# A change to a kernel

A Trainium2 kernel in Tile. Each change is traced through the code before it is run; then its result is given, and at the end why.

## The inputs

From the reference program:

~~~python
D_MODEL = 2048
BATCH = 1
SEQ = 256
DEPTH = 1
N_BRANCH = 4
BRANCH_WIDTH = D_MODEL // 4
LRU_WIDTH = BRANCH_WIDTH
LRU_BLOCKS = 8
LRU_BLOCK_DIM = LRU_WIDTH // LRU_BLOCKS
LRU_CONV = 4
LRU_C = 8.0
POOL_WIDTH = BRANCH_WIDTH
POOL_WINDOWS = (2, 4, 8, 16)
POOL_GROUPS = 4
POOL_GROUP_DIM = POOL_WIDTH // POOL_GROUPS
SCONV_WIDTH = BRANCH_WIDTH
SCONV_K = 3
ATTN_HEADS = 8
HEAD_DIM = BRANCH_WIDTH // ATTN_HEADS
ATTN_WIDTH = ATTN_HEADS * HEAD_DIM
Q_BLOCK = 128
D_FF = 4 * D_MODEL
EPS = 1e-6
IN_SIZES = (LRU_WIDTH, POOL_WIDTH, 3 * SCONV_WIDTH, 3 * ATTN_WIDTH, ATTN_HEADS, N_BRANCH * D_MODEL)
N_IN = sum(IN_SIZES)
HEAD_DIM_2 = 128
DIL_GROUPS = ((128, 1), (512, 4), (2048, 16))
HEADS_PER_DIL_GROUP = 4
N_HEADS_A = HEADS_PER_DIL_GROUP * len(DIL_GROUPS)
N_HEADS_B = 4
WIDTH_A = N_HEADS_A * HEAD_DIM_2
WIDTH_B = N_HEADS_B * HEAD_DIM_2
A_OUT = HEADS_PER_DIL_GROUP * HEAD_DIM_2
D_IN = 3 * WIDTH_A + 3 * WIDTH_B + 2 * D_MODEL
D_FF_2 = 5632
CONV_WIDTH = 3
def setup_inputs(seed=0):
    out = dict(first_inputs(seed))
    for name, value in second_inputs(seed + 1).items():
        if name != "x":
            out[name + "_2"] = value
    return out
def setup_inputs(seed=0):
    import zlib
    import numpy as np
    out = dict(_drawn_inputs(seed))
    spreads = {}
    factors = {'lru_br': 40.266, 'lru_bi': 28.859, 'q_norm_g': 4.137, 'k_norm_g': 4.253, 'conv_b_2': 8.0}
    for name, (base, spread) in spreads.items():
        noise = np.random.default_rng([zlib.crc32(name.encode()), seed]).standard_normal(out[name].shape)
        drawn = base * np.exp(spread * noise) if base else spread * noise
        out[name] = __import__('jax').numpy.asarray(drawn.astype(out[name].dtype))
    for name, factor in factors.items():
        out[name] = (out[name] * factor).astype(out[name].dtype)
    return out
~~~

## The kernel

This version passes the check below. Parts that the changes do not touch are left out, as marked.

~~~python
import math
from contextlib import ExitStack
import numpy as np
import concourse.bass as bass
import concourse.tile as tile
from concourse import mybir
from concourse._compat import with_exitstack
F32 = mybir.dt.float32
F32R = mybir.dt.float32r
AF = mybir.ActivationFunctionType
ALU = mybir.AluOpType
P = 128
SEQ = 256
D = 2048
NT = D // P
EPS = 1e-6
NEG = -1e30
FF1 = 8192
FF2 = 5632
C1 = [8] * 8
C2 = [8, 8, 8, 8, 6, 6]
HD2 = 128
SCALE2 = 1.0 / math.sqrt(HD2)
NRAW = 3
NHI = 7
NLO = 6
NGRAN = 54
WIDTH = 2
def _units(w, gk, nb):
    k, n = w.shape
    a = w.reshape(k // (gk * P), gk, P, n // (nb * P), nb * P)
    return np.ascontiguousarray(a.transpose(3, 0, 2, 1, 4)).reshape(-1, P, gk * nb * P)
def _chunk_units(w, chunks):
    outs, o = [], 0
    for c in chunks:
        outs.append(_units(w[o:o + c * P], c, 2).reshape(-1))
        o += c * P
    return np.concatenate(outs)
def _chan(v):
    return np.asarray(v).reshape(-1, P).T
VEC = {}
def _vec_layout():
    o = 0
    for name, n in (
        ("norm_mix_g", 16), ("norm_mlp_g", 16), ("lru_w", 16), ("lru_b", 4), ("lru_br", 4),
        ("lru_bi", 4), ("lru_lam", 4), ("pool_scale", 4), ("sconv_w", 12), ("q_g", 1), ("k_g", 1),
        ("forget_b", 1), ("g_mix_pre_2", 16), ("g_mix_post_2", 16), ("g_ffn_pre_2", 16),
        ("g_ffn_post_2", 16), ("conv_w_2", 264), ("conv_b_2", 88),
    ):
        VEC[name] = (o, n)
        o += n
    return o
NVEC = _vec_layout()
def _pack(inp):
    i = {k: np.asarray(v) for k, v in inp.items()}
    a = {}
    def acts(x):
        t = x.reshape(SEQ, -1).T
        return np.ascontiguousarray(t.reshape(-1, P, SEQ).transpose(1, 0, 2)).reshape(P, -1)
# ... lines 60 to 92 left out
    def head(m, h):
        return m[:, h * P:(h + 1) * P]
# ... lines 95 to 107 left out
    up = i["w_up_2"][0]
    up = np.stack([up[:, :FF2].reshape(D, 44, P), up[:, FF2:].reshape(D, 44, P)], 2).reshape(D, -1)
# ... lines 110 to 113 left out
    vec = np.zeros((P, NVEC), np.float32)
    def put(name, m):
        o, n = VEC[name]
        vec[:, o:o + n] = m
# ... lines 118 to 126 left out
    put("q_g", np.tile(i["q_norm_g"][0], 2)[:, None])
    put("k_g", np.tile(i["k_norm_g"][0], 2)[:, None])
# ... lines 129 to 160 left out
    def tri384(m):
        return np.concatenate([m[:P, :P], m[P:, :]], 1)
# ... lines 163 to 181 left out
class Group:
    def __init__(self, kind, nb, units, hl, evac, need=None, pair=False):
        self.kind, self.nb, self.units, self.hl, self.evac = kind, nb, units, hl, evac
        self.need, self.pair = need, pair
        self.nkt = sum(k for _, k in units)
class Unit:
    def __init__(self, ap, width):
        self.ap, self.width = ap, width
class Slot:
    def __init__(self, g, u, k0, nk, gk0):
        self.g, self.u, self.k0, self.nk, self.gk0 = g, u, k0, nk, gk0
        self.first = self.last = False
class Builder:
    def __init__(self, tc, ctx, a, out):
        self.tc, self.nc, self.a, self.out = tc, tc.nc, a, out
        pool = lambda name, **kw: ctx.enter_context(tc.tile_pool(name=name, **kw))
        self.cp = pool("cp", bufs=1)
        self.wp = pool("wp", bufs=1)
        self.gp = pool("gp", bufs=1)
        self.tp = pool("tp", bufs=1)
        self.pp = pool("pp", bufs=1, space=bass.MemoryType.PSUM)
        self.side, self.late = [], []
        self.n = 0
    def gran(self, shape=(P, 2, SEQ), dt=F32):
        self.n += 1
        return self.gp.tile(list(shape), dt, name=f"g{self.n}", tag="g", bufs=NGRAN)
    def tmp(self, shape=(P, 2, SEQ), dt=F32, tag="t", bufs=3):
        self.n += 1
        return self.tp.tile(list(shape), dt, name=f"t{self.n}", tag=tag, bufs=bufs)
    def small(self, n=2):
        self.n += 1
        return self.tp.tile([P, n], F32, name=f"s{self.n}", tag="s", bufs=24)
    def ps(self):
        self.n += 1
        return self.pp.tile([P, 512], F32, name=f"m{self.n}", tag="m", bufs=4)
    def load(self, src):
        t = self.gran(src.shape)
        self.nc.sync.dma_start(t, src)
        return t
    def vec(self, name, j=0):
        o, n = VEC[name]
        return self.vecs[:, o + j:o + j + 1]
# ... lines 224 to 248 left out
    def run(self, groups):
        nc = self.nc
        slots, units = self.slots(groups)
        st = {"dma": 0, "hi": 0, "lo": 0}
        def dma():
            if st["dma"] == len(units):
                return
            u = units[st["dma"]]
            st["dma"] += 1
            self.n += 1
            u.t = self.wp.tile([P, u.width], F32, name=f"wr{self.n}", tag="raw", bufs=NRAW)
            nc.sync.dma_start(u.t, u.ap)
        def hi():
            if st["hi"] == len(slots):
                return
            s = slots[st["hi"]]
            st["hi"] += 1
            w = s.g.nb * P
            s.src = s.u.t[:, s.k0 * w:(s.k0 + s.nk) * w]
            self.n += 1
            s.hi = self.wp.tile([P, s.nk * w], F32R, name=f"wh{self.n}", tag="hi", bufs=NHI)
            nc.scalar.copy(s.hi, s.src)
        def lo():
            if st["lo"] == len(slots):
                return
            s = slots[st["lo"]]
            st["lo"] += 1
            w = s.g.nb * P
            self.n += 1
            s.lo = self.wp.tile([P, s.nk * w], F32R, name=f"wl{self.n}", tag="lo", bufs=NLO)
            nc.vector.tensor_tensor(s.lo, s.src, s.hi, op=ALU.subtract)
            if s.u.last is s:
                dma()
        self.prologue(dma)
        while st["dma"] < NRAW:
            dma()
        hi()
        for i in range(NHI - 1):
            if st["hi"] < NHI - 1:
                hi()
            if st["lo"] < NLO - 1:
                lo()
            self.pump()
        ended = []
        for s in slots:
            g = s.g
            while len(g.hl) < s.gk0 + s.nk or (s.first and g.need and not g.need()):
                assert self.late or self.side
                self.pump()
            if s.first:
                self.n += 1
                g.ps = self.pp.tile([P, 2, 512], F32, name=f"mm{self.n}", tag="mm", bufs=2)
            self.matmuls(s)
            new = [e for e in (x.evac(x.ps) for x in ended) if self.step(e)]
            self.pump()
            hi()
            lo()
            self.late += [e for e in new if self.step(e)]
            ended = [g] if s.last else []
        self.late += [e.evac(e.ps) for e in ended]
        while self.late or self.side:
            self.pump()
    def matmuls(self, s):
        nc, g, hi, lo = self.nc, s.g, s.hi, s.lo
        w = g.nb * P
        for j in range(s.nk):
            kt = s.gk0 + j
            x = g.hl[kt]
            first, last = kt == 0, kt == g.nkt - 1
            if g.kind == "as":
                for t in range(2):
                    xh, xl = x[:, t * P:(t + 1) * P], x[:, SEQ + t * P:SEQ + (t + 1) * P]
                    o = g.ps[:, t, :]
                    nc.tensor.matmul(o, xh, hi[:, j * w:(j + 1) * w], start=first, stop=False)
                    nc.tensor.matmul(o, xh, lo[:, j * w:(j + 1) * w], start=False, stop=False)
                    nc.tensor.matmul(o, xl, hi[:, j * w:(j + 1) * w], start=False, stop=last)
                continue
            for b in range(g.nb):
                o = g.ps[:, b, :]
                h = hi[:, j * w + b * P:j * w + (b + 1) * P]
                l = lo[:, j * w + b * P:j * w + (b + 1) * P]
                if g.kind == "fold":
                    o = o[:, 0:SEQ]
                    nc.tensor.matmul(o, h, x[:, 0:SEQ], start=first, stop=False)
                    nc.tensor.matmul(o, h, x[:, SEQ:], start=False, stop=False)
                    nc.tensor.matmul(o, l, x[:, 0:SEQ], start=False, stop=last)
                else:
                    nc.tensor.matmul(o, h, x, start=first, stop=False)
                    nc.tensor.matmul(o[:, SEQ:], l, x[:, 0:SEQ], start=False, stop=last)
    def step(self, g):
        try:
            next(g)
            return True
        except StopIteration:
            return False
    def pump(self):
        self.late = [g for g in self.late if self.step(g)]
        head = self.side[:WIDTH]
        keep = [g for g in head if self.step(g)]
        self.side = keep + self.side[len(head):]
    def split_act(self, hl, src, scale=None):
        nc = self.nc
        if scale is None:
            nc.scalar.copy(hl[:, 0:SEQ], src)
            nc.vector.tensor_tensor(hl[:, SEQ:], src, hl[:, 0:SEQ], op=ALU.subtract)
        else:
            nc.scalar.activation(hl[:, 0:SEQ], src, AF.Copy, scale=scale)
            nc.vector.scalar_tensor_tensor(hl[:, SEQ:], src, scale, hl[:, 0:SEQ], op0=ALU.mult, op1=ALU.subtract)
    def split_to(self, lst, srcs):
        nc = self.nc
        hls = []
        for src, g in srcs:
            hl = self.hl_tile()
            if g is None:
                nc.scalar.copy(hl[:, 0:SEQ], src)
            else:
                nc.scalar.activation(hl[:, 0:SEQ], src, AF.Copy, scale=g)
            hls.append(hl)
        yield
        for (src, g), hl in zip(srcs, hls):
            if g is None:
                nc.vector.tensor_tensor(hl[:, SEQ:], src, hl[:, 0:SEQ], op=ALU.subtract)
            else:
                nc.vector.scalar_tensor_tensor(hl[:, SEQ:], src, g, hl[:, 0:SEQ], op0=ALU.mult, op1=ALU.subtract)
            lst.append(hl)
    def hl_tile(self):
        return self.gran((P, 2 * SEQ), F32R)
    def sum_ps(self, ps, dst, nb=2):
        nc = self.nc
        t = self.tmp()
        nc.scalar.copy(t[:, 0:nb], ps[:, 0:nb, SEQ:])
        yield
        nc.vector.tensor_tensor(dst, ps[:, 0:nb, 0:SEQ], t[:, 0:nb], op=ALU.add)
    def add_ps(self, ps, acc):
        nc = self.nc
        t = self.tmp()
        nc.scalar.copy(t, ps[:, :, SEQ:])
        yield
        nc.vector.tensor_tensor(acc, acc, t, op=ALU.add)
        nc.vector.tensor_tensor(acc, acc, ps[:, :, 0:SEQ], op=ALU.add)
    def sq_acc(self, st, src):
        nc = self.nc
        t = self.gran() if st.get("acc") is None else self.tmp()
        nc.scalar.activation(t, src, AF.Square)
        yield
        if st.get("acc") is None:
            st["acc"] = t
        else:
            nc.vector.tensor_tensor(st["acc"], st["acc"], t, op=ALU.add)
    def rstd(self, st):
        nc = self.nc
        acc = st["acc"]
        ps = self.ps()
        for t in range(2):
            for h in range(2):
                nc.tensor.matmul(ps[:, 2 * t:2 * t + 2], acc[:, h, t * P:(t + 1) * P], self.ones[:, 0:2],
                                 start=h == 0, stop=h == 1)
        v, y, u = self.small(), self.small(), self.small()
        nc.vector.tensor_scalar(v, ps[:, 0:4:2], 1.0 / D, EPS, op0=ALU.mult, op1=ALU.add)
        nc.scalar.activation(u, v, AF.Sqrt)
        nc.vector.reciprocal(y, u)
        self.newton(y, v, u)
        st["tok"] = y
        yield
        b = self.gran((P, 2, P))
        for t in range(2):
            nc.vector.tensor_scalar(b[:, t], self.ones, y[:, t:t + 1], None, op0=ALU.mult)
        ps2 = self.ps()
        for t in range(2):
            nc.tensor.matmul(ps2[:, t * P:(t + 1) * P], b[:, t], self.ident, start=True, stop=True)
        row = self.gran()
        nc.scalar.copy(row[:, 0], ps2[:, 0:SEQ])
        nc.scalar.copy(row[:, 1], ps2[:, 0:SEQ])
        st["row"] = row
        yield
    def newton(self, y, v, u):
        nc = self.nc
        nc.vector.tensor_tensor(u, y, y, op=ALU.mult)
        nc.vector.tensor_tensor(u, u, v, op=ALU.mult)
        nc.vector.tensor_scalar(u, u, -0.5, 1.5, op0=ALU.mult, op1=ALU.add)
        nc.vector.tensor_tensor(y, y, u, op=ALU.mult)
    def prologue(self, dma):
        nc, a = self.nc, self.a
        self.vecs = self.cp.tile([P, NVEC], F32, name="vecs")
        nc.sync.dma_start(self.vecs, a["vec"])
        x = [self.gran() for _ in range(8)]
        ax = a["x"].rearrange("p (t n s) -> p t n s", n=2, s=SEQ)
        def loadx(q):
            for t in range(2 * q, 2 * q + 2):
                nc.sync.dma_start(x[t], ax[:, t])
        loadx(0)
        dma()
        base = self.cp.tile([P, a["c_base"].shape[1]], F32, name="base")
        nc.sync.dma_start(base, a["c_base"])
        loadx(1)
        loadx(2)
        dma()
        loadx(3)
        self.ident = base[:, 0:P]
        self.ones = base[:, P:2 * P]
        self.inv = base[:, 2 * P:2 * P + 16]
        self.selw = base[:, 2 * P + 16:2 * P + 160]
        self.hmask = base[:, 2 * P + 160:2 * P + 168]
        self.st1 = {}
        def prep():
            for t in range(8):
                for j in range(2):
                    hl = self.hl_tile()
                    self.split_act(hl, x[t][:, j], self.vec("norm_mix_g", 2 * t + j))
                    self.xn1.append(hl)
                yield
            for t in range(8):
                yield from self.sq_acc(self.st1, x[t])
            yield from self.rstd(self.st1)
            x.clear()
        self.side.append(prep())
    def normed(self, st, ps, dst, nb=2):
        yield from self.sum_ps(ps, dst, nb)
        while "row" not in st:
            yield
        self.nc.vector.tensor_tensor(dst, dst, st["row"][:, 0:nb], op=ALU.mult)
    def block1(self):
        nc, a = self.nc, self.a
        G = []
        self.xn1 = xn = []
        st = None
# ... lines 475 to 477 left out
        done = {"n": 0}
        def side(gen):
            def wrapped():
                yield from gen
                done["n"] += 1
            self.side.append(wrapped())
        def proj(lst, starts):
            def evac(ps):
                t = self.gran()
                yield from self.normed(self.st1, ps, t)
                lst.append(t)
                for n, fn in starts:
                    if len(lst) == n:
                        side(fn())
            return evac
        def evac_f(ps):
            t = self.gran()
            self.selt = [self.load(a["c_selt"][:, i * 512:(i + 1) * 512]) for i in range(2)]
            self.caus = self.load(a["c_caus"])
            yield from self.normed(self.st1, ps, t[:, 0:1], 1)
            f.append(t)
            side(self.attn1(qk, f, v))
        def evac_v(ps):
            while "tok" not in self.st1:
                yield
            for t in range(2):
                o = self.gran((P, 512))
                nc.scalar.activation(o, ps[:, t], AF.Copy, scale=self.st1["tok"][:, t:t + 1])
                v.append(o)
            self.wlru = [self.load(a["w_lru"][:, i * 512:(i + 1) * 512]) for i in range(2)]
            self.wpool = self.load(a["w_pool"])
        def us(ap, per, nk):
            return [[(ap[g * per + j], nk) for j in range(per)] for g in range(ap.shape[0] // per)]
        lru = lambda: self.lru(xs)
        starts = [(2, lru)] + [(3 + g // 2, (lambda g=g: self.pool(xs, g, g + 1))) for g in (1, 3)]
        starts = [(2, lru), (3, lambda: self.pool(xs, 0)), (4, lambda: self.pool(xs, 1))]
        starts += [(7, lambda: self.sconv(xs, 0)), (10, lambda: self.sconv(xs, 1))]
        for u in us(a["w_v"], 4, 4):
            G.append(Group("as", 4, u, xn, evac_v))
        for u in us(a["w_qk"], 2, 8):
            G.append(Group("ws", 2, u, xn, proj(qk, [])))
        for u in us(a["w_f"], 1, 16):
            G.append(Group("ws", 1, u, xn, evac_f))
        for u in us(a["w_xs"], 2, 8):
            G.append(Group("ws", 2, u, xn, proj(xs, starts)))
        gate = {}
        self.merged = merged = []
        macc = {}
        def evac_gate(j, k):
            def evac(ps):
                t = self.gran()
                yield from self.normed(self.st1, ps, t)
                gate[j, k] = t
            return evac
        def evac_branch(j, k):
            def evac(ps):
                g = gate.pop((j, k))
                nc.scalar.activation(g, g, AF.Sigmoid)
                yield
                if k == 0:
                    macc[j] = self.gran()
                    nc.vector.tensor_tensor(macc[j], ps[:, :, 0:SEQ], g, op=ALU.mult)
                else:
                    nc.vector.tensor_tensor(g, ps[:, :, 0:SEQ], g, op=ALU.mult)
                    nc.vector.tensor_tensor(macc[j], macc[j], g, op=ALU.add)
                if k == 0 and j >= 6:
                    ax = a["x"].rearrange("p (t n s) -> p t n s", n=2, s=SEQ)
                    for q in range(4 * j - 24, 4 * j - 20):
                        self.x[q] = self.load(ax[:, q])
                if k == 3:
                    yield
                    m = macc.pop(j)
                    yield from self.split_to(merged, [(m[:, b], None) for b in range(2)])
            return evac
        NSIDE = 6
        gu, bu = us(a["w_gate"], 2, 8), us(a["w_branch"], 1, 4)
        AHEAD = 2
# ... lines 555 to 565 left out
        def evac_out(t):
            def evac(ps):
                yield from self.add_ps(ps, self.x[t])
                yield
                yield from self.split_to(u1, [(self.x[t][:, b], self.vec("norm_mlp_g", 2 * t + b)) for b in range(2)])
                yield from self.sq_acc(self.st2, self.x[t])
                if t == 7:
                    self.side.append(self.rstd(self.st2))
            return evac
        for t, u in enumerate(us(a["w_out"], 2, 8)):
            G.append(Group("ws", 2, u, merged, evac_out(t)))
        hid = [[] for _ in C1]
        self.st3 = {}
        self.xn2 = []
        def evac_up(c):
            def evac(ps):
                s, h = self.tmp(tag="v", bufs=4), self.tmp(tag="v", bufs=4)
                yield from self.normed(self.st2, ps, s)
                nc.vector.scalar_tensor_tensor(h, s, 0.0, s, op0=ALU.max, op1=ALU.mult)
                yield
                yield from self.split_to(hid[c], [(h[:, b], None) for b in range(2)])
            return evac
        def evac_down(c, t):
            def evac(ps):
                yield from self.add_ps(ps, self.x[t])
                if c == len(C1) - 1:
                    yield
                    yield from self.split_to(self.xn2, [(self.x[t][:, b], self.vec("g_mix_pre_2", 2 * t + b)) for b in range(2)])
                    yield from self.sq_acc(self.st3, self.x[t])
                    if t == 7:
                        self.side.append(self.rstd(self.st3))
            return evac
        up = us(a["w_up"], 2, 8)
# ... lines 599 to 606 left out
        ui = 0
# ... lines 608 to 616 left out
    def lru(self, xs):
# ... lines 618 to 631 left out
        us = []
# ... lines 633 to 685 left out
        xs[0] = xs[1] = None
    def emit_y(self, k, t, src, scale=None):
        hl = self.hl_tile()
        self.split_act(hl, src, scale)
        self.y[k][t] = hl
    def pool(self, xs, half):
        nc = self.nc
        x = xs[2 + half]
        for j in range(2):
            g = 2 * half + j
            src = x[:, j]
            s = None
            for d in range(g + 1):
                k = 1 << d
                n = self.gran((P, SEQ))
                nc.vector.tensor_tensor(n[:, k:], src[:, k:], src[:, :SEQ - k], op=ALU.add)
                nc.vector.tensor_copy(n[:, 0:k], src[:, 0:k])
                src = n
                if d % 2:
                    yield
            win = 2 << g
            pl = self.tmp((P, SEQ), tag="h", bufs=3)
            nc.vector.scalar_tensor_tensor(pl, src, 1.0 / win, x[:, j], op0=ALU.mult, op1=ALU.subtract)
            e = self.small(16)
            nc.vector.tensor_tensor(e[:, 0:win - 1], src[:, 0:win - 1], self.inv[:, 0:win - 1], op=ALU.mult)
            nc.vector.tensor_tensor(pl[:, 0:win - 1], e[:, 0:win - 1], x[:, j, 0:win - 1], op=ALU.subtract)
            yield
            ps = self.ps()
            nc.tensor.matmul(ps[:, 0:SEQ], self.wpool[:, g * P:(g + 1) * P], pl, start=True, stop=True)
            yield
            self.emit_y(1, g, ps[:, 0:SEQ], self.vec("pool_scale", g))
            yield
        xs[2 + half] = None
    def sconv(self, xs, half):
        nc = self.nc
        a, b, c = xs[4 + 3 * half], xs[5 + 3 * half], xs[6 + 3 * half]
        flat = [a[:, 0], a[:, 1], b[:, 0], b[:, 1], c[:, 0], c[:, 1]]
        for j in range(2):
            t = 2 * half + j
            gb, gc, xc = flat[3 * j:3 * j + 3]
            v = self.tmp((P, SEQ), tag="h", bufs=3)
            o = self.gran((P, SEQ))
            nc.vector.tensor_tensor(v, gc, xc, op=ALU.mult)
            nc.vector.tensor_scalar(o, v, self.vec("sconv_w", 8 + t), None, op0=ALU.mult)
            yield
            for k in (1, 2):
                nc.vector.scalar_tensor_tensor(o[:, k:], v[:, :SEQ - k], self.vec("sconv_w", (2 - k) * 4 + t),
                                               o[:, k:], op0=ALU.mult, op1=ALU.add)
            nc.vector.tensor_tensor(o, o, gb, op=ALU.mult)
            yield
            self.emit_y(2, t, o)
            yield
        for q in range(3):
            xs[4 + 3 * half + q] = None
    def attn1(self, qk, f, v):
        nc = self.nc
        H = 8
# ... lines 743 to 756 left out
        L, X = lx[:, 0], lx[:, 1]
# ... lines 758 to 761 left out
        yield
        ps = self.ps()
        for t in range(4):
            sq = self.tmp()
            nc.scalar.activation(sq, qk[t], AF.Square)
            for j in range(2):
                i = 2 * t + j
                c0 = 16 - 2 * i
                nc.tensor.matmul(ps[:, 0:SEQ], self.selw[:, c0:c0 + P], sq[:, j], start=i == 0, stop=i == 7)
            yield
        vv, r = self.gran(), self.gran()
# ... lines 773 to 791 left out
        for t in range(4):
# ... lines 793 to 795 left out
            for hh in range(2):
# ... lines 797 to 808 left out
                S = self.ps()
# ... lines 810 to 834 left out
        for i, (lo, hi) in enumerate(((0, P), (P, 384))):
# ... lines 836 to 840 left out
        for i, (lo, hi) in enumerate(((0, P), (P, 384))):
            nc.scalar.activation(e[:, lo:hi], e[:, lo:hi], AF.Exp, bias=ng[:, i:i + 1], accum_out=sm[:, i:i + 1])
        return e, sm
    def rowscale(self, e, r):
        for i, (lo, hi) in enumerate(((0, P), (P, 384))):
            self.nc.vector.tensor_scalar(e[:, lo:hi], e[:, lo:hi], r[:, i:i + 1], None, op0=ALU.mult)
    def transp(self, e):
        nc = self.nc
        ps = self.ps()
        for i in range(3):
            nc.tensor.transpose(ps[:, i * P:(i + 1) * P], e[:, i * P:(i + 1) * P], self.ident)
        yield
        pt = self.gran((P, 384))
        nc.vector.tensor_copy(pt, ps[:, 0:384])
        yield
        return pt
    def pv(self, y, v, pt, first, last):
        nc = self.nc
        nc.tensor.matmul(y[:, 0:SEQ], v[:, 0], pt[:, 0:SEQ], start=first, stop=False)
        nc.tensor.matmul(y[:, P:SEQ], v[:, 1], pt[:, SEQ:384], start=False, stop=last)
    def block2(self):
        nc, a = self.nc, self.a
        G = []
        xn, st = self.xn2, self.st3
        self.y2 = [[None] * 4, [None] * 4]
        v, cur, bms = [], [], {}
        done = {"n": 0}
        def side(gen):
            def wrapped():
                yield from gen
                done["n"] += 1
            self.side.append(wrapped())
        def us(ap, per, nk):
            return [[(ap[g * per + j], nk) for j in range(per)] for g in range(ap.shape[0] // per)]
        def evac_v(ps):
            while "tok" not in st:
                yield
            if not v:
                self.stick_c = [self.load(a["c_stick"][:, 0:512]), self.load(a["c_stick"][:, 512:640])]
            for t in range(2):
                o = self.gran((P, 512))
                nc.scalar.activation(o, ps[:, t], AF.Copy, scale=st["tok"][:, t:t + 1])
                v.append(o)
        def evac_qk(i):
            def evac(ps):
                t = self.gran()
                yield from self.normed(st, ps, t)
                cur.append(t)
                if i < 4:
                    side(self.stick(i, t, v))
                    cur.clear()
                    return
                s = (i - 4) // 3
                if len(cur) == 1:
                    bms[s] = [self.load(a["c_bm"][4 * g + s]) for g in range(3)]
                if len(cur) == 3:
                    side(self.dil(s, list(cur), v, bms.pop(s)))
                    cur.clear()
            return evac
# ... lines 900 to 910 left out
        def evac_gate(j, k):
            def evac(ps):
                t = self.gran()
                yield from self.normed(st, ps, t)
                gate[j, k] = t
            return evac
        def evac_branch(j, k):
            def evac(ps):
                g = gate.pop((j, k))
                nc.scalar.activation(g, g, AF.Sigmoid)
                yield
                if k == 0:
                    macc[j] = self.gran()
                    nc.vector.tensor_tensor(macc[j], ps[:, :, 0:SEQ], g, op=ALU.mult)
                else:
                    nc.vector.tensor_tensor(g, ps[:, :, 0:SEQ], g, op=ALU.mult)
                    m = macc.pop(j)
                    nc.vector.tensor_tensor(m, m, g, op=ALU.add)
                    yield
                    yield from self.split_to(merged, [(m[:, b], None) for b in range(2)])
            return evac
        AHEAD = 4
# ... lines 933 to 941 left out
        mix = [None] * 8
        raw = {}
        def load_p(t, lst):
            if t == 4:
                raw["p"] = self.load(a["p"].rearrange("p (n s) -> p n s", n=2))
            if t == 6:
                yield from self.split_to(lst, [(raw["p"][:, b], None) for b in range(2)])
        st4, st5, st6 = {}, {}, {}
        u2, ph = [], []
        e = [None] * 8
        def post(src, sta, gname, then):
            yield from self.rstd(sta)
            for t in range(8):
                row = sta["row"]
                nc.vector.tensor_tensor(src[t], src[t], row, op=ALU.mult)
                for b in range(2):
                    nc.vector.scalar_tensor_tensor(self.x[t][:, b], src[t][:, b], self.vec(gname, 2 * t + b),
                                                   self.x[t][:, b], op0=ALU.mult, op1=ALU.add)
                yield
                yield from then(t)
        def then_ffn(t):
            yield from self.split_to(u2, [(self.x[t][:, b], self.vec("g_ffn_pre_2", 2 * t + b)) for b in range(2)])
        def mixpost():
            yield from post(mix, st4, "g_mix_post_2", then_ffn)
            mix.clear()
            for t in range(8):
                yield from self.sq_acc(st5, self.x[t])
            yield from self.rstd(st5)
        def evac_out(t):
            def evac(ps):
                mix[t] = self.gran()
                yield from self.sum_ps(ps, mix[t])
                yield
                yield from self.sq_acc(st4, mix[t])
                yield from load_p(t, pt)
                if t == 7:
                    self.side.append(mixpost())
            return evac
        for t, u in enumerate(us(a["w2_out"], 2, 8)):
            G.append(Group("ws", 2, u, merged, evac_out(t)))
        pt, pt2 = [], []
        def evac_ple(t):
            def evac(ps):
                e[t] = self.gran()
                yield from self.sum_ps(ps, e[t])
            return evac
        pu = us(a["w2_ple"], 1, 2)
        for t in range(4):
            G.append(Group("ws", 2, pu[t], pt, evac_ple(t)))
        hid = [[] for _ in C2]
        f = [None] * 8
        def evac_up(c, i):
            def evac(ps):
                s, v2 = self.tmp(tag="v", bufs=4), self.tmp(tag="v", bufs=4)
                yield from self.normed(st5, ps, s)
                yield
                w = lambda b, k: self.vec("conv_w_2", (2 * i + b) * 3 + k)
                for b in range(2):
                    nc.scalar.activation(v2[:, b], s[:, b], AF.Identity, scale=w(b, 2),
                                         bias=self.vec("conv_b_2", 2 * i + b))
                yield
                for b in range(2):
                    for k in (1, 2):
                        nc.vector.scalar_tensor_tensor(v2[:, b, k:], s[:, b, :SEQ - k], w(b, 2 - k), v2[:, b, k:],
                                                       op0=ALU.mult, op1=ALU.add)
                gt, val = v2[:, 0], v2[:, 1]
                yield
                t = self.tmp((P, SEQ), tag="h", bufs=3)
                nc.scalar.activation(t, gt, AF.Square)
                yield
                nc.vector.tensor_scalar(t, t, 0.044715, 1.0, op0=ALU.mult, op1=ALU.add)
                nc.vector.tensor_tensor(t, t, gt, op=ALU.mult)
                nc.vector.tensor_tensor(val, val, gt, op=ALU.mult)
                yield
                nc.scalar.activation(t, t, AF.Sigmoid, scale=2.0 * math.sqrt(2.0 / math.pi))
                yield
                nc.vector.tensor_tensor(t, t, val, op=ALU.mult)
                yield
                yield from self.split_to(hid[c], [(t, None)])
            return evac
        def then_ple(t):
            yield from self.split_to(ph, [(self.x[t][:, b], None) for b in range(2)])
        def ffnpost():
            yield from post(f, st6, "g_ffn_post_2", then_ple)
            f.clear()
        def evac_down(c, t):
            def evac(ps):
                if c == 0:
                    f[t] = self.gran()
                    yield from self.sum_ps(ps, f[t])
                else:
                    yield from self.add_ps(ps, f[t])
                if c == len(C2) - 1:
                    yield
                    yield from self.sq_acc(st6, f[t])
                    yield from load_p(t, pt2)
                    if t == 7:
                        self.side.append(ffnpost())
            return evac
        up = us(a["w2_up"], 2, 8)
        downs, o = [], 0
        for c, n in enumerate(C2):
            row = []
            for t in range(8):
                el = P * n * 256
                row.append([(a["w2_down"][o:o + el].rearrange("(p e) -> p e", p=P), n)])
                o += el
            downs.append(row)
        ui = 0
        for c in range(len(C2) + 1):
            if c < len(C2):
                for _ in range(C2[c]):
                    G.append(Group("ws", 2, up[ui], u2, evac_up(c, ui)))
                    ui += 1
            if c > 0:
                for t in range(8):
                    G.append(Group("ws", 2, downs[c - 1][t], hid[c - 1], evac_down(c - 1, t)))
        for t in range(4, 8):
            G.append(Group("ws", 2, pu[t], pt2, evac_ple(t)))
        def evac_pg(t):
            def evac(ps):
                s = self.tmp(tag="v", bufs=4)
                yield from self.sum_ps(ps, s)
                nc.scalar.activation(s, s, AF.Sigmoid)
                yield
                nc.vector.tensor_tensor(s, s, e[t], op=ALU.mult)
                nc.vector.tensor_tensor(self.x[t], self.x[t], s, op=ALU.add)
                nc.sync.dma_start(self.out.rearrange("p (t n s) -> p t n s", n=2, s=SEQ)[:, t], self.x[t])
            return evac
        for t, u in enumerate(us(a["w2_pg"], 2, 8)):
            G.append(Group("ws", 2, u, ph, evac_pg(t)))
        return G
    def stick(self, h, qk, v):
        nc = self.nc
        q, k = qk[:, 0], qk[:, 1]
        mask = self.stick_c[0][:, 0:384]
        ntri = self.stick_c[0][:, 384:512]
        nones = self.stick_c[1]
        S = self.ps()
        nc.tensor.matmul(S[:, 0:SEQ], k[:, 0:P], q, start=True, stop=True)
        nc.tensor.matmul(S[:, SEQ:384], k[:, P:], q[:, P:], start=True, stop=True)
        yield
        e, z = self.gran((P, 384)), self.gran((P, 384))
        nc.scalar.activation(e, S[:, 0:384], AF.Abs, scale=SCALE2)
        nc.scalar.activation(e, e, AF.Exp, scale=-1.0)
        nc.scalar.activation(e, e, AF.Ln, bias=1.0)
        nc.vector.tensor_scalar(z, S[:, 0:384], SCALE2, None, op0=ALU.mult)
        yield
        sp = self.gran((P, 384))
        nc.vector.scalar_tensor_tensor(e, z, 0.0, e, op0=ALU.max, op1=ALU.add)
        nc.vector.tensor_tensor(sp, e, mask, op=ALU.mult)
        nc.vector.tensor_tensor(z, z, e, op=ALU.subtract)
        yield
        ps = self.ps()
        nc.tensor.matmul(ps[:, 0:SEQ], ntri, sp[:, 0:SEQ], start=True, stop=False)
        nc.tensor.matmul(ps[:, P:SEQ], nones, sp[:, SEQ:384], start=False, stop=True)
        nc.tensor.matmul(ps[:, SEQ:384], ntri, sp[:, SEQ:384], start=True, stop=True)
        yield
        nc.vector.tensor_tensor(z, z, ps[:, 0:384], op=ALU.add)
        nc.scalar.activation(z, z, AF.Exp)
        nc.vector.tensor_tensor(z, z, mask, op=ALU.mult)
        yield
        y = self.ps()
        vv = [v[0][:, h * P:(h + 1) * P], v[1][:, h * P:(h + 1) * P]]
        nc.tensor.matmul(y[:, 0:SEQ], vv[0], z[:, 0:SEQ], start=True, stop=False)
        nc.tensor.matmul(y[:, P:SEQ], vv[1], z[:, SEQ:384], start=False, stop=True)
        yield
        hl = self.hl_tile()
        self.split_act(hl, y[:, 0:SEQ])
        self.y2[1][h] = hl
    def dil(self, s, qks, v, bms):
# ... lines 1113 to 1115 left out
        for g in range(3):
            bm = bms[g]
            q, k = qks[g][:, 0], qks[g][:, 1]
            S = self.ps()
# ... lines 1120 to 1154 left out
        hl = self.hl_tile()
        self.split_act(hl, y[:, 0:SEQ])
        self.y2[0][s] = hl
@with_exitstack
def body(ctx: ExitStack, tc: tile.TileContext, a, out):
    b = Builder(tc, ctx, a, out)
    ctx.enter_context(tc.manual_schedule())
    groups = b.block1()
    groups += b.block2()
    b.run(groups)
def kernel(**inputs):
    import concourse.bacc as _bacc
    from concourse.bass_utils import run_bass_kernel_spmd as _run
    arrays = {f"in_{n}_dram": v for n, v in _pack(inputs).items()}
    nc = _bacc.Bacc("TRN2", target_bir_lowering=False, num_devices=1)
    a = {n[3:-5]: nc.dram_tensor(n, v.shape, F32, kind="ExternalInput").ap() for n, v in arrays.items()}
    out = nc.dram_tensor("out_0_dram", (P, NT * SEQ), F32, kind="ExternalOutput").ap()
    with tile.TileContext(nc) as tc:
        body(tc, a, out)
    r = _run(nc, [arrays], core_ids=[0])
    o = np.asarray(r.results[0]["out_0_dram"]).reshape(P, NT, SEQ)
    return np.ascontiguousarray(o.transpose(2, 1, 0)).reshape(1, SEQ, D)
~~~

## The check

Each version is built for the chip and then run in the instruction-level simulator with its race detector on. The run must end, and the outputs must be finite and agree with the reference within bounds. A version can fail by a data race, a semaphore race, a deadlock, NaN or inf, wrong values, a read of memory that it has not written, or a refusal by the build. The simulator fills memory that was never written with NaN and refuses most reads of bytes that still belong to an earlier tile. Tile gives a tile its slot at its first write; tiles of one tag take their slots in the order in which the code first writes them, while other ready work may be reordered; a deadlock over slots is found when the kernel is built. The race detector takes semaphore waits and drains, with what follows from them, as order. Queue order serves between TensorE's matmuls and transposes, except in the row-tile case below; on another engine it does not order a compute instruction's write after an earlier compute instruction's read, whatever the distance. It also counts as data races, when nothing orders them, two engines on one PSUM bank and 32-partition quadrant, reads included; two matmuls from different row tiles of one tiling mode into one bank and quadrant; and two Pool instructions in which different Q7 cores both read or both write the same 16 partitions, the cores being counted from each operand's start partition. A wait on an engine's compute instruction covers its earlier compute instructions. Most reads of SBUF or PSUM bytes last written under another tensor's name are refused, padding included.

## Change 1, to the kernel above

~~~diff
--- before.py
+++ after.py
@@ -205,7 +205,7 @@
     def gran(self, shape=(P, 2, SEQ), dt=F32):
         self.n += 1
         return self.gp.tile(list(shape), dt, name=f"g{self.n}", tag="g", bufs=NGRAN)
-    def tmp(self, shape=(P, 2, SEQ), dt=F32, tag="t", bufs=3):
+    def tmp(self, shape=(P, 2, SEQ), dt=F32, tag="t", bufs=2):
         self.n += 1
         return self.tp.tile(list(shape), dt, name=f"t{self.n}", tag=tag, bufs=bufs)
     def small(self, n=2):
@@ -282,13 +282,11 @@
         self.prologue(dma)
         while st["dma"] < NRAW:
             dma()
-        hi()
         for i in range(NHI - 1):
-            if st["hi"] < NHI - 1:
-                hi()
+            self.pump()
+            hi()
             if st["lo"] < NLO - 1:
                 lo()
-            self.pump()
         ended = []
         for s in slots:
             g = s.g
@@ -388,31 +386,39 @@
         nc.vector.tensor_tensor(acc, acc, ps[:, :, 0:SEQ], op=ALU.add)
     def sq_acc(self, st, src):
         nc = self.nc
-        t = self.gran() if st.get("acc") is None else self.tmp()
+        t = self.gran()
         nc.scalar.activation(t, src, AF.Square)
         yield
         if st.get("acc") is None:
             st["acc"] = t
         else:
             nc.vector.tensor_tensor(st["acc"], st["acc"], t, op=ALU.add)
-    def rstd(self, st):
-        nc = self.nc
-        acc = st["acc"]
+    def rstd(self, st, tail=None):
+        nc = self.nc
+        parts = [st["acc"]]
+        if tail is not None:
+            t = self.gran()
+            nc.scalar.activation(t, tail, AF.Square)
+            parts.append(t)
+            yield
         ps = self.ps()
         for t in range(2):
-            for h in range(2):
-                nc.tensor.matmul(ps[:, 2 * t:2 * t + 2], acc[:, h, t * P:(t + 1) * P], self.ones[:, 0:2],
-                                 start=h == 0, stop=h == 1)
+            n = 0
+            for acc in parts:
+                for h in range(2):
+                    n += 1
+                    nc.tensor.matmul(ps[:, 2 * t:2 * t + 2], acc[:, h, t * P:(t + 1) * P], self.ones[:, 0:2],
+                                     start=n == 1, stop=n == 2 * len(parts))
         v, y, u = self.small(), self.small(), self.small()
         nc.vector.tensor_scalar(v, ps[:, 0:4:2], 1.0 / D, EPS, op0=ALU.mult, op1=ALU.add)
         nc.scalar.activation(u, v, AF.Sqrt)
         nc.vector.reciprocal(y, u)
         self.newton(y, v, u)
         st["tok"] = y
-        yield
         b = self.gran((P, 2, P))
         for t in range(2):
             nc.vector.tensor_scalar(b[:, t], self.ones, y[:, t:t + 1], None, op0=ALU.mult)
+        yield
         ps2 = self.ps()
         for t in range(2):
             nc.tensor.matmul(ps2[:, t * P:(t + 1) * P], b[:, t], self.ident, start=True, stop=True)
@@ -430,20 +436,22 @@
     def prologue(self, dma):
         nc, a = self.nc, self.a
         self.vecs = self.cp.tile([P, NVEC], F32, name="vecs")
-        nc.sync.dma_start(self.vecs, a["vec"])
+        nc.sync.dma_start(self.vecs[:, 0:16], a["vec"][:, 0:16])
         x = [self.gran() for _ in range(8)]
         ax = a["x"].rearrange("p (t n s) -> p t n s", n=2, s=SEQ)
-        def loadx(q):
-            for t in range(2 * q, 2 * q + 2):
-                nc.sync.dma_start(x[t], ax[:, t])
+        def loadx(t):
+            nc.sync.dma_start(x[t], ax[:, t])
         loadx(0)
+        dma()
+        loadx(1)
+        dma()
+        nc.sync.dma_start(self.vecs[:, 16:], a["vec"][:, 16:])
+        loadx(2)
         dma()
         base = self.cp.tile([P, a["c_base"].shape[1]], F32, name="base")
         nc.sync.dma_start(base, a["c_base"])
-        loadx(1)
-        loadx(2)
-        dma()
-        loadx(3)
+        for t in range(3, 8):
+            loadx(t)
         self.ident = base[:, 0:P]
         self.ones = base[:, P:2 * P]
         self.inv = base[:, 2 * P:2 * P + 16]
@@ -512,8 +520,8 @@
         starts = [(2, lru)] + [(3 + g // 2, (lambda g=g: self.pool(xs, g, g + 1))) for g in (1, 3)]
         starts = [(2, lru), (3, lambda: self.pool(xs, 0)), (4, lambda: self.pool(xs, 1))]
         starts += [(7, lambda: self.sconv(xs, 0)), (10, lambda: self.sconv(xs, 1))]
-        for u in us(a["w_v"], 4, 4):
-            G.append(Group("as", 4, u, xn, evac_v))
+        G.append(Group("as", 4, [(a["w_v"][i, :, j * 1024:(j + 1) * 1024], 2) for i in range(4) for j in range(2)],
+                       xn, evac_v))
         for u in us(a["w_qk"], 2, 8):
             G.append(Group("ws", 2, u, xn, proj(qk, [])))
         for u in us(a["w_f"], 1, 16):
@@ -579,7 +587,7 @@
         self.xn2 = []
         def evac_up(c):
             def evac(ps):
-                s, h = self.tmp(tag="v", bufs=4), self.tmp(tag="v", bufs=4)
+                s, h = self.tmp(tag="v", bufs=3), self.tmp(tag="w", bufs=2)
                 yield from self.normed(self.st2, ps, s)
                 nc.vector.scalar_tensor_tensor(h, s, 0.0, s, op0=ALU.max, op1=ALU.mult)
                 yield
@@ -762,7 +770,7 @@
         yield
         ps = self.ps()
         for t in range(4):
-            sq = self.tmp()
+            sq = self.gran()
             nc.scalar.activation(sq, qk[t], AF.Square)
             for j in range(2):
                 i = 2 * t + j
@@ -949,33 +957,49 @@
         st4, st5, st6 = {}, {}, {}
         u2, ph = [], []
         e = [None] * 8
-        def post(src, sta, gname, then):
-            yield from self.rstd(sta)
-            for t in range(8):
-                row = sta["row"]
-                nc.vector.tensor_tensor(src[t], src[t], row, op=ALU.mult)
-                for b in range(2):
-                    nc.vector.scalar_tensor_tensor(self.x[t][:, b], src[t][:, b], self.vec(gname, 2 * t + b),
-                                                   self.x[t][:, b], op0=ALU.mult, op1=ALU.add)
-                yield
-                yield from then(t)
-        def then_ffn(t):
-            yield from self.split_to(u2, [(self.x[t][:, b], self.vec("g_ffn_pre_2", 2 * t + b)) for b in range(2)])
+        def post(src, sta, gname, lst, gain):
+            yield from self.rstd(sta, src[7])
+            row, prev = sta["row"], None
+            for t in range(9):
+                if t < 8:
+                    x = self.x[t]
+                    nc.vector.tensor_tensor(src[t], src[t], row, op=ALU.mult)
+                    for b in range(2):
+                        nc.vector.scalar_tensor_tensor(x[:, b], src[t][:, b], self.vec(gname, 2 * t + b), x[:, b],
+                                                       op0=ALU.mult, op1=ALU.add)
+                if prev:
+                    self.step(prev)
+                if t < 8:
+                    prev = self.split_to(lst, [(x[:, b], gain and self.vec(gain, 2 * t + b)) for b in range(2)])
+                    next(prev)
+                yield
+            src.clear()
         def mixpost():
-            yield from post(mix, st4, "g_mix_post_2", then_ffn)
-            mix.clear()
-            for t in range(8):
-                yield from self.sq_acc(st5, self.x[t])
+            yield from post(mix, st4, "g_mix_post_2", u2, "g_ffn_pre_2")
+            acc = self.gran()
+            nc.scalar.activation(acc, self.x[0], AF.Square)
+            sq = []
+            for t in range(1, 8, 2):
+                yield
+                for q in sq:
+                    nc.vector.tensor_tensor(acc, acc, q, op=ALU.add)
+                sq = [self.gran() for q in self.x[t:t + 2]]
+                for q, x in zip(sq, self.x[t:t + 2]):
+                    nc.scalar.activation(q, x, AF.Square)
+            yield
+            nc.vector.tensor_tensor(acc, acc, sq[0], op=ALU.add)
+            st5["acc"] = acc
             yield from self.rstd(st5)
         def evac_out(t):
             def evac(ps):
                 mix[t] = self.gran()
                 yield from self.sum_ps(ps, mix[t])
+                if t == 7:
+                    self.side.append(mixpost())
+                    return
                 yield
                 yield from self.sq_acc(st4, mix[t])
                 yield from load_p(t, pt)
-                if t == 7:
-                    self.side.append(mixpost())
             return evac
         for t, u in enumerate(us(a["w2_out"], 2, 8)):
             G.append(Group("ws", 2, u, merged, evac_out(t)))
@@ -992,9 +1016,10 @@
         f = [None] * 8
         def evac_up(c, i):
             def evac(ps):
-                s, v2 = self.tmp(tag="v", bufs=4), self.tmp(tag="v", bufs=4)
+                s = self.tmp(tag="v", bufs=3)
                 yield from self.normed(st5, ps, s)
                 yield
+                v2 = self.tmp(tag="w", bufs=2)
                 w = lambda b, k: self.vec("conv_w_2", (2 * i + b) * 3 + k)
                 for b in range(2):
                     nc.scalar.activation(v2[:, b], s[:, b], AF.Identity, scale=w(b, 2),
@@ -1019,11 +1044,6 @@
                 yield
                 yield from self.split_to(hid[c], [(t, None)])
             return evac
-        def then_ple(t):
-            yield from self.split_to(ph, [(self.x[t][:, b], None) for b in range(2)])
-        def ffnpost():
-            yield from post(f, st6, "g_ffn_post_2", then_ple)
-            f.clear()
         def evac_down(c, t):
             def evac(ps):
                 if c == 0:
@@ -1032,11 +1052,12 @@
                 else:
                     yield from self.add_ps(ps, f[t])
                 if c == len(C2) - 1:
+                    if t == 7:
+                        self.side.append(post(f, st6, "g_ffn_post_2", ph, None))
+                        return
                     yield
                     yield from self.sq_acc(st6, f[t])
                     yield from load_p(t, pt2)
-                    if t == 7:
-                        self.side.append(ffnpost())
             return evac
         up = us(a["w2_up"], 2, 8)
         downs, o = [], 0
@@ -1051,7 +1072,7 @@
         for c in range(len(C2) + 1):
             if c < len(C2):
                 for _ in range(C2[c]):
-                    G.append(Group("ws", 2, up[ui], u2, evac_up(c, ui)))
+                    G.append(Group("ws", 2, up[ui], u2, evac_up(c, ui), pair=ui == 0))
                     ui += 1
             if c > 0:
                 for t in range(8):
@@ -1060,7 +1081,7 @@
             G.append(Group("ws", 2, pu[t], pt2, evac_ple(t)))
         def evac_pg(t):
             def evac(ps):
-                s = self.tmp(tag="v", bufs=4)
+                s = self.tmp(tag="v", bufs=3)
                 yield from self.sum_ps(ps, s)
                 nc.scalar.activation(s, s, AF.Sigmoid)
                 yield
@@ -1069,7 +1090,7 @@
                 nc.sync.dma_start(self.out.rearrange("p (t n s) -> p t n s", n=2, s=SEQ)[:, t], self.x[t])
             return evac
         for t, u in enumerate(us(a["w2_pg"], 2, 8)):
-            G.append(Group("ws", 2, u, ph, evac_pg(t)))
+            G.append(Group("ws", 2, u, ph, evac_pg(t), pair=t == 0))
         return G
     def stick(self, h, qk, v):
         nc = self.nc
~~~

### Trace

1. Hunks, in order.
- `tmp`: tag "t" goes from 3 slots to 2.
- `run` warm-up: the lone `hi()` goes, and each of the 6 trips pumps first, then `hi()`, and in the first five then `lo()`.
- `sq_acc`: every square goes to tag "g" (54 slots).
- `rstd`: optional `tail` square as a second matmul part; the yield moves after the writes of `b`.
- `prologue`: `vecs` is loaded in two DMAs, `x` is loaded tile by tile, and `dma()` is called three times.
- `w_v`: 8 half units of 1024 columns, 2 k-tiles each.
- block1 `evac_up`: `s` in "v" (3 slots), `h` in "w" (2).
- `attn1`: `sq` moves to "g".
- block2 `post`/`mixpost`/`evac_out`: rewritten. `evac_up`: `s` in "v" (3), `v2` in "w" (2). `ffnpost` goes; `pair=` on the first up and pg group; `evac_pg` uses "v" with 3.

2. Warm-up: is `s.u.t` set before `hi()` uses it? Three raw units are loaded at the start. A `w_v` unit is now one slot if a slot holds 1024 columns. Trip 1: `hi` slot 0, `lo` slot 0, then `if s.u.last is s: dma()` loads unit 3. Trip 4 needs unit 3, which is there. Five `lo` calls load units 3 to 7. Trip 6 takes unit 5, and the first main trip takes unit 6. Closed.

3. Is a slot 1024 columns? `slots` is left out. The pools bound it: 54 grans of 2 KiB are 108 KiB and raw is 3 x 8 = 24 KiB. Thirteen hi/lo tiles of 8 KiB would be 104 KiB more, 236 in all, above the about 208 usable KiB that the Trainium skill gives. At 4 KiB they are 52 KiB. So an up group (16 k-tiles, nb 2) takes 4 slots of 4 k-tiles, if slots fill the tile.

4. `vecs`: the first pump needs `norm_mix_g`, columns 0 to 15, written by the first DMA; the rest is written before any emitted reader. The `w_v` slice of 1024 columns is 2 k-tiles of 512. Closed.

5. `rstd` with tail: is `st["acc"]` complete? For `mix`, group 6 ends four slots before group 7, and its add is emitted two pumps after its evac began. For `f`, evac 6 sits in `self.late`; `pump` steps `late` before `side`, and the matmul reads acc a step after `rstd` starts. Start flags: `n == 1` to `n == 4` cover both parts. Closed.

6. `post`: trip 0 writes x[0] and starts its split; trip 1 runs `self.step(prev)`, appending 2 tiles; trip 8 appends the last two, giving 16. `gain and self.vec(...)` gives None for `ph`, which `split_to` accepts. `src.clear()` follows trip 8. Slicing `self.x[t:t + 2]` needs a list; its creation is left out.

7. Tag "t" at 2: `sum_ps` writes `t` in the evac's first step and reads it in the second, in the same trip of `run`. `ended` holds one group. The printed squares moved to "g". Parts of `lru` and `dil` are left out. No overfill is shown.

8. Block1 tag "w": `h` is written with the row multiply, copied one pump later, subtracted two pumps later. Groups are about four slots apart; no third `h` is open.

9. Block2 tag "w": how long does one `v2` live? Number the steps after the row multiply. B: Identity on ScalarE writes `v2`. C: VectorE taps. D: `nc.scalar.activation(t, gt, AF.Square)`. E: VectorE products. F: Sigmoid on ScalarE. G: `tensor_tensor(t, t, val)`, the last read of `v2`. A yield separates each, so B to G spans 5 pumps. With groups 4 slots apart and no waiting, B falls at b, b+4, b+8 and G at b+5: two are open, which fits.

10. When is `st5["row"]` ready? Let P0 be the pump in which `post` trip 8 completes `u2`. P1: acc square of x[0]. P2: squares of x[1], x[2]. P3 and P4: adds and further squares. P5: adds and the square of x[7]. P6: last add and `rstd` first part. P7: `row`, in the side part of the pump, after `late`.

11. Main loop, taking `pair` as slot-by-slot interleave (its code is left out). Group 0 starts with `u2` at 4, after trip 2. Slots g0k0, g1k0, g0k1, g1k1, g0k2, g1k2 pump trips 3 to 8, so P0 is in g1k2. g0k3 pumps P1, g1k3 pumps P2, and evac 0 writes `s0` and waits in `while "row" not in st`. At P3 evac 1 writes `s1` and waits. g2k0 to g2k3 pump P3 to P6. In g3k0, P7 sets `row`; after it evac 2 writes `s2`, finds the row, multiplies, and yields. "v" is full at three, with no fourth yet.

12. P8: evacs 0 and 1 multiply; evac 2 runs B: `v2` of group 2 takes the first "w" slot. P9: evac 0 runs B and takes the second. Evac 1 runs B: a third "w" tile, with two slots. It needs the G of group 2 or of group 0. Group 2's D Square is issued at P10 and group 0's at P11, both on ScalarE, behind the blocked Identity. The Trainium skill states ScalarE is strict FIFO, so with the instructions kept in written order neither G comes: a cycle.

13. Does it hang on the pairing guess? Without interleave, g0k3 waits for P0 and pumps P1. Group 1's evac starts at P6, group 0's and 1's B both fall at P9, and group 2's B at P11, while group 0's G is at P14 and its F at P13 on ScalarE behind that B. Same cycle. The earlier single tag of 4 let a blocked `v2` take an `s` slot released by C, a VectorE step needing no later ScalarE work, so the split into "v" and "w" removed that exit.

14. What could save it: other ready ScalarE work being moved ahead of the blocked Identity. Step D takes tag "h" and touches no further "w" slot, so a reordering scheduler could finish group 2 first. `ctx.enter_context(tc.manual_schedule())` reads as keeping written order, but its inside is not printed. This is the main doubt.

15. Remaining: of "v" and "w", the `pair` on pg touches "v" only; `evac_pg` holds `s` for two steps with no wait on a row, so three slots suffice. The extra "g" squares are short-lived; the full gran total cannot be formed with lines left out.

16. Weighing. Weights, slices, flags and the statistics order close. The one fault that follows from printed lines is the two-slot "w" tag: three `v2` tiles open when several up groups have waited for `st5["row"]`, the third write standing on ScalarE in front of the work that frees a slot. It appears with or without interleave. The forecast is a deadlock over slots found at build, unless ready work is moved ahead of the blocked write.

Verdict before the run: it deadlocks (chance of passing: 32 in 100).

### Result

The version deadlocked.

~~~text
DeadlockException: Deadlock detected!
Tile t3111_19175 (needed by I-19176, InstActivation from kernel.py::1025) is waiting for a slot of tag 'w' of pool 'tp' (bufs=2); all of that tag's slots are held by t3107_19149, t3110_19172.
Tile wr3125_19249 (needed by I-19250, InstDMACopy from kernel.py::260) is waiting for a slot of tag 'raw' of pool 'wp' (bufs=3); all of that tag's slots are held by wr3091_19056, wr3106_19127, wr3114_19186.
If the tiles on a line above must be live at the same time, raise bufs= for their tag or give some of them another tag.
  line 1193, in kernel: with tile.TileContext(nc) as tc:
~~~

## Trying a fix

Step 12 found this fault: t3111_19175, written by the Identity at line 1025, is the third `v2`, and t3107_19149 and t3110_19172 fill tag 'w' (bufs=2). The wr3125 line is likely a consequence. Pooling "v" and "w" as five "v" slots restores the exit.

~~~diff
--- before.py
+++ after.py
@@ -588,5 +588,5 @@
         def evac_up(c):
             def evac(ps):
-                s, h = self.tmp(tag="v", bufs=3), self.tmp(tag="w", bufs=2)
+                s, h = self.tmp(tag="v", bufs=5), self.tmp(tag="v", bufs=5)
                 yield from self.normed(self.st2, ps, s)
                 nc.vector.scalar_tensor_tensor(h, s, 0.0, s, op0=ALU.max, op1=ALU.mult)
@@ -1017,8 +1017,8 @@
         def evac_up(c, i):
             def evac(ps):
-                s = self.tmp(tag="v", bufs=3)
+                s = self.tmp(tag="v", bufs=5)
                 yield from self.normed(st5, ps, s)
                 yield
-                v2 = self.tmp(tag="w", bufs=2)
+                v2 = self.tmp(tag="v", bufs=5)
                 w = lambda b, k: self.vec("conv_w_2", (2 * i + b) * 3 + k)
                 for b in range(2):
@@ -1082,5 +1082,5 @@
         def evac_pg(t):
             def evac(ps):
-                s = self.tmp(tag="v", bufs=3)
+                s = self.tmp(tag="v", bufs=5)
                 yield from self.sum_ps(ps, s)
                 nc.scalar.activation(s, s, AF.Sigmoid)
~~~

Three `s` and two `v2` fill five slots; the third `v2` then needs only group 2's taps on VectorE to free its `s`. Five tiles of 2 KiB equal the former three plus two, so space is unchanged. Block 1 gains the same exit. Tag "h" may see a fourth tile, but the copy that leads to its release is written before the blocked Square. Left-out uses and later faults remain the risk. Chance of passing: 82 in 100.

The patched version gave wrong values.

~~~text
output 0 (1, 256, 2048): relative error 1.589e-01 (under 2e-2 is asked for); farthest at (0, 230, 1957): 0.3948116898536682 for 2.615204334259033
~~~

### A second try, on top of the first

The first fault is gone: the build ends and the run finishes. The 1.589e-01 error shows another that it hid. `hid[c]` is appended in order of completion, while the down weights index it by k-tile. Evacs 0 and 1 wait in `late` for `st5["row"]`, which `side` sets after `late` has been stepped. Evac 2 then takes its second step in the same trip, through `self.late += [e for e in new if self.step(e)]`, finds the row and stays one pump ahead, so the list becomes 2, 0, 1. `pair=ui == 0` likely brought three evacs to that row. A repair must append in starting order. Delaying evac 2 could align three "h" tiles before a fourth, so only publication is ordered. Block 1's `evac_up` gets the same guard.

~~~diff
--- before.py
+++ after.py
@@ -370,4 +370,8 @@
                 nc.vector.scalar_tensor_tensor(hl[:, SEQ:], src, g, hl[:, 0:SEQ], op0=ALU.mult, op1=ALU.subtract)
             lst.append(hl)
+    def split_turn(self, lst, queue, new, srcs):
+        yield from self.split_to(new, srcs)
+        while queue and queue[0]:
+            lst.extend(queue.pop(0))
     def hl_tile(self):
         return self.gran((P, 2 * SEQ), F32R)
@@ -584,13 +588,16 @@
             G.append(Group("ws", 2, u, merged, evac_out(t)))
         hid = [[] for _ in C1]
+        turns = [[] for _ in C1]
         self.st3 = {}
         self.xn2 = []
         def evac_up(c):
             def evac(ps):
+                new = []
+                turns[c].append(new)
                 s, h = self.tmp(tag="v", bufs=5), self.tmp(tag="v", bufs=5)
                 yield from self.normed(self.st2, ps, s)
                 nc.vector.scalar_tensor_tensor(h, s, 0.0, s, op0=ALU.max, op1=ALU.mult)
                 yield
-                yield from self.split_to(hid[c], [(h[:, b], None) for b in range(2)])
+                yield from self.split_turn(hid[c], turns[c], new, [(h[:, b], None) for b in range(2)])
             return evac
         def evac_down(c, t):
@@ -1014,7 +1021,10 @@
             G.append(Group("ws", 2, pu[t], pt, evac_ple(t)))
         hid = [[] for _ in C2]
+        turns = [[] for _ in C2]
         f = [None] * 8
         def evac_up(c, i):
             def evac(ps):
+                new = []
+                turns[c].append(new)
                 s = self.tmp(tag="v", bufs=5)
                 yield from self.normed(st5, ps, s)
@@ -1043,5 +1053,5 @@
                 nc.vector.tensor_tensor(t, t, val, op=ALU.mult)
                 yield
-                yield from self.split_to(hid[c], [(t, None)])
+                yield from self.split_turn(hid[c], turns[c], new, [(t, None)])
             return evac
         def evac_down(c, t):
~~~

Evacs start in group order, so each reserves its place at its first step, and finished tiles enter `hid[c]` only behind all earlier ones. Every allocation and engine instruction up to the down groups keeps its place, so the slot order that already built should hold; later groups wait for the same count. A tile may be published a pump or two late, which matters little. The remaining risk is a second wrong value in left-out slot code or in the paired groups. Chance of passing: 86 in 100.

The patched version passed the check.

The pass confirms that one five-slot "v" tag ends the deadlock and that appending in starting order restores the values; the patched version was not run on a chip. It cures both faults. The exact order 2, 0, 1 rests on left-out `slots` code. The patch gives up the separate "w" tag, at the same slot total. Neither block's guard was tested alone, so that block 2's is the one that restored the values is reasoned from the code; `lst.append(t)` in `proj` also goes by completion.

## Why change 1 failed

The rule that decides the deadlock, shown by the message: a tile takes its slot at its first write, and one whose tag is full waits for a holder's last access. The Trainium skill gives ScalarE as strict FIFO, so with the written order kept a blocked first write there also holds back every later ScalarE step that a holder's last read needs. In the kernel before change 1, one tag "v" of four served both tiles; a slot freed by the VectorE taps of `s` could likely serve `v2` (reasoned from the code).

The second fault has its own rule, from the printed `matmuls`: `x = g.hl[kt]` pairs the activation at a list position with the weights of that k-tile. Of the list, the wait in `run` tests only `len(g.hl)`, so a list with the right tiles in the wrong order passes it, and the matmuls read finite but mismatched data. Slots and semaphores see nothing wrong in that. Before change 1 the evacs likely met `st5["row"]` at a time that kept them in starting order.

On a chip. The build stops while the instructions are being ordered, so no program exists and nothing reaches a chip.

The trace in hindsight. Step 12 decided the deadlock. The order of the names fits it: t3107, two names that a `hi` and a `lo` tile would fill, then t3110 and t3111 side by side, as when one group's Identity falls in P8 and two more in P9. Step 13's uninterleaved order would put the two neighbouring names first, so the message favours step 11's guess about `pair`, whose handling is left out. The holders' groups are not named in the message.

Step 14's doubt is settled: nothing ready was moved ahead of the blocked Identity in a way that freed a slot. Steps 3 and 11 rested on the left-out `slots`.

Steps 11 and 12 already had evac 2 finding the row a pump before evacs 0 and 1, but did not follow that order into `hid[c]`. Step 16's statement that the fault in "w" was the one that follows from printed lines therefore did not hold: the wrong order showed as wrong values once the deadlock was gone. The pass of the patched version also settles step 15's open gran total for that version.

To carry over. When a shared slot tag is split or shrunk, count the tiles open when several waiting generators are released by one event, and check whether the blocked first write stands on an in-order engine ahead of work that a holder's last read needs. Then check whether a generator that arrives late can overtake those that waited, and whether a list that they append to is read by position.
